# A change to a kernel

A Trainium2 kernel in raw Bass. Each change is traced through the code before it is run; then its result is given, and at the end why.

## The inputs

From the reference program:

~~~python
D_MODEL = 1024
BATCH = 1
SEQ = 256
DEPTH = 1
GLA_HEADS = 4
GLA_DK = 64
GLA_DV = 128
GLA_LOWRANK = 16
GLA_TAU = 16.0
GLA_CHUNK = 64
MOBA_HEADS = 8
MOBA_DH = 64
MOBA_BLOCK = 256
MOBA_TOPK = 3
MOBA_QCHUNK = 128
REL_BUCKETS = 32
REL_MAX_DIST = 128
MEM_LEN = 256
MEM_HEADS = 4
MEM_DH = 128
N_GROUPS = 4
EXPERTS_PER_GROUP = 8
N_EXPERTS = N_GROUPS * EXPERTS_PER_GROUP
TOPK_IN_GROUP = 2
D_EXPERT = 512
MOE_BLOCK = 128
EPS = 1e-6
GLA_QK = GLA_HEADS * GLA_DK
GLA_V = GLA_HEADS * GLA_DV
MOBA_W = MOBA_HEADS * MOBA_DH
MEM_W = MEM_HEADS * MEM_DH
IN_SPLITS = (GLA_QK, GLA_QK, GLA_V, GLA_V, GLA_LOWRANK, MOBA_W, MOBA_W, MOBA_W, D_MODEL, D_MODEL)
D_IN = sum(IN_SPLITS)
SPLIT_POINTS = tuple(sum(IN_SPLITS[:i + 1]) for i in range(len(IN_SPLITS) - 1))
DEPTH_2 = 2
DIFF_HEADS = 4
DIFF_HEAD_DIM = 64
DIFF_WIDTH = DIFF_HEADS * 2 * DIFF_HEAD_DIM
SB_HEADS = 8
SB_HEAD_DIM = 64
SB_WIDTH = SB_HEADS * SB_HEAD_DIM
IN_COLS = 3 * DIFF_WIDTH + 3 * SB_WIDTH + 2 * D_MODEL
def setup_inputs(seed=0):
    out = dict(first_inputs(seed))
    for name, value in second_inputs(seed + 1).items():
        if name != "x":
            out[name + "_2"] = value
    return out
def setup_inputs(seed=0):
    import zlib
    import numpy as np
    out = dict(_drawn_inputs(seed))
    spreads = {}
    factors = {'g_mem': 4.167,
     'g_cross': 3.888,
     'b_gate_2': 8.0,
     'diff_subln_2': 4.814,
     'norm_ffn_2': 3.074,
     'norm_final_2': 8.043,
     'g_moe': 3.242,
     'b_router_group': 8.0,
     'b_router_expert': 3.523}
    for name, (base, spread) in spreads.items():
        noise = np.random.default_rng([zlib.crc32(name.encode()), seed]).standard_normal(out[name].shape)
        drawn = base * np.exp(spread * noise) if base else spread * noise
        out[name] = __import__('jax').numpy.asarray(drawn.astype(out[name].dtype))
    for name, factor in factors.items():
        out[name] = (out[name] * factor).astype(out[name].dtype)
    return out
~~~

## The kernel

This version passes the check below. Parts that the changes do not touch are left out, as marked.

~~~python
import math
from contextlib import ExitStack
import concourse.bass as bass
import numpy as np
from concourse import mybir
F32 = mybir.dt.float32
F32R = mybir.dt.float32r
BF16 = mybir.dt.bfloat16
I32 = mybir.dt.int32
U32 = mybir.dt.uint32
ALU = mybir.AluOpType
ACT = mybir.ActivationFunctionType
AX = mybir.AxisListType.X
P = 128
T = 256
TB = T // P
D = 1024
KT = D // P
EPS = 1e-6
BIG = 1.0e30
HALF = 512
# ... lines 22 to 28 left out
RING = 6
LAYERS = 2
CA = dict(ident=(0, 128), later=(128, 128), earlier=(256, 128), ones=(384, 128), m64=(512, 64), iota=(576, 128))
# ... lines 32 to 44 left out
def constants():
# ... lines 46 to 48 left out
        at, n = table[name]
# ... lines 50 to 75 left out
    bucket = np.where(n < 16, n, np.minimum(large, 31))
    put(CA_W + CB_W, CC, "buckets", ((bucket[None, :] == np.arange(32)[:, None]) & (dist >= 0)[None, :]).astype(np.float32))
    return c
GATE_HALVES = [[] for _ in range(8)]
# ... lines 80 to 87 stand in the diff
    for h in range(2, 8):
        g += [f"mt_{h}"]
        if h + 2 < 8:
            g += [f"ms{h + 2}"]
# ... lines 92 to 98 left out
    first = list(g)
# ... lines 100 to 122 left out
    plan, use = {}, [0] * 8
    bank = 0
    for name in first:
        plan[name] = (bank, use[bank])
        use[bank] += 1
        bank = (bank + 1) % 8
    for i, name in enumerate(["n_moe", "route"] + [f"ht{i}" for i in range(4)] + ["rank"]):
        plan[name] = (i % 4, use[i % 4])
        use[i % 4] += 1
    before_experts = list(use)
    for i in range(4):
        plan[f"acc{i}"] = (4 + i, use[4 + i])
        use[4 + i] += 1
    bank = 0
    for name in second:
        plan[name] = (bank, use[bank])
# ... lines 139 to 150 left out
RAW = 2
assert len(FIRST_CHUNKS) % RAW == 0 and len(LAYER_CHUNKS) % RAW == 0
GROUPS = 3 * PAIRS
CHUNK = {}
LAST_GROUP = {}
for _i, (_name, _g) in enumerate(FIRST_CHUNKS):
    CHUNK[_name] = (_i % RAW, _i // RAW)
    LAST_GROUP[_name] = _g
for _l in range(LAYERS):
    for _i, (_name, _g) in enumerate(LAYER_CHUNKS):
# ... lines 161 to 169 stand in the diff
        def sb(name, shape, dt=F32):
            return ctx.enter_context(nc.sbuf_tensor(name, shape, dt))
        def sem(name):
            return ctx.enter_context(nc.semaphore(name))
        tail_hn = sb("tail_hn", [P, 4096])
        tail, hn = tail_hn[:, 0:2048], tail_hn[:, 2048:4096].rearrange("p (k n) -> p k n", k=KT)
        xres = sb("xres", [P, KT, T])
# ... lines 177 to 179 left out
        SQ = sb("SQ", [P, 2048])
        TMP = sb("TMP", [P, 1536])
        sm = sb("sm", [P, 96])
        cnt = sb("cnt", [P, 1], I32)
        with ExitStack() as over:
            hx, G, SZ, KV, ring = (over.enter_context(nc.sbuf_tensor(n, [P, w], F32)) for n, w in (
# ... lines 186 to 190 left out
            ring = ring[:, :].rearrange("p (s n) -> p s n", s=RING)
        hnr = sb("hnr", [P, 2, KT, T], F32R)
        Gr = sb("Gr", [P, 6144], F32R)
        SKr = sb("SKr", [P, 6144], F32R)
        sb("raw_space", [P, RAW * 4096])
        parts = sb("parts", [P, 4, 4096], F32R)
        ps = [ctx.enter_context(nc.psum_tensor(f"bank{i}", [P, HALF], F32)) for i in range(8)]
        hankel_dram = nc.dram_tensor("hankel_rows", (8, 384), F32, kind="Internal").ap()
        def view(t, at, *dims):
            n = int(np.prod(dims))
            v = t[:, at:at + n]
            if len(dims) == 2:
                return v.rearrange("p (a b) -> p a b", b=dims[1])
            if len(dims) == 3:
                return v.rearrange("p (a b c) -> p a b c", b=dims[1], c=dims[2])
            return v
# ... lines 207 to 209 left out
        ident, later, earlier, ones, m64, iota = (const(ca, CA, n) for n in CA)
        rope, cosT, sinT, causal, strict = (const(cb, CB, n) for n in CB)
        eps_col, eps2_col = sm[:, 0:1], sm[:, 92:93]
        both_gains, both_weight = gcol[:, NROWS:NROWS + 8], sm[:, 76:84]
        def gain(name, k):
            at, n = ROWS[name]
            return gcol[:, at + k:at + k + 1]
        wide = [ring[:, s, :].rearrange("p (k n) -> p k n", k=8) for s in range(RING)]
# ... lines 218 to 222 left out
        def part(chunk, which):
            name = chunk.split(".")[0]
            k = 4 if name.startswith(("down", "proj")) else 8
            return parts[:, 2 * (SPLIT.index(chunk) % 2) + which, :].rearrange("p (k n) -> p k n", k=k)
        hn_parts = (hnr[:, 0], hnr[:, 1])
# ... lines 228 to 238 stand in the diff
        grows = G[0:NROWS, 1024:1152]
        bias = view(tail, 0, 8, T)
        kc, vc = view(KV, 0, 4, T), view(KV, 1024, TB, HALF)
        qg, kg, vg, rg = view(G, 0, 2, T), view(G, 512, 2, T), view(G, 1024, TB, HALF), view(G, 2048, 4, T)
        qm, km, vm = view(G, 3072, 4, T), view(G, 4096, 4, T), view(G, 5120, TB, HALF)
# ... lines 244 to 246 left out
        walr, wau = view(cb, 0, KT, 16), cb[0:16, 128:384]
        wr, brow = view(cb, 384, KT, 36), cb[:, 672:708]
# ... lines 249 to 272 left out
        ahead, ahead4 = TMP[:, 1024:1088], TMP[:, 1088:1096]
        zero, ones_b, later_b = (TMP[:, at:at + n].bitcast(BF16) for at, n in ((1104, 68), (1172, 64), (1236, 64)))
        def small(at, n):
            return view(rt, at, TB, n)
# ... lines 277 to 283 stand in the diff
        od = dq
        p1 = [KV[:, 384 * i:384 * i + 384] for i in range(2)]
        p2 = [KV[:, 768 + 384 * i:768 + 384 * i + 384] for i in range(2)]
        lbeta = [tail[:, 384 * i:384 * i + 384] for i in range(2)]
# ... lines 288 to 290 left out
        bank_full = [sem(f"bank_full{i}") for i in range(8)]
        bank_free = [sem(f"bank_free{i}") for i in range(8)]
        slot_landed = [sem(f"slot_landed{i}") for i in range(RAW)]
        store_landed = [sem(f"store_landed{i}") for i in range(5)]
        over_landed = [sem(f"over_landed{i}") for i in range(3)]
        tail_landed, const_in, rows_in, mem_in, x_in, bias_in, small_in, router_in, cb_in, lam_in = (
            sem(n) for n in ("tail_landed", "const_in", "rows_in", "mem_in", "x_in", "bias_in", "small_in",
                             "router_in", "cb_in", "lam_in"))
        urow_masked, urow_stored, hankel_in = sem("urow_masked"), sem("urow_stored"), sem("hankel_in")
        high_made, low_made, down_used = sem("high_parts_made"), sem("low_parts_made"), sem("down_chunk_used")
        hn_high, hn_split, z_high, z_split = sem("hn_high"), sem("hn_split"), sem("z_high"), sem("z_split")
        hid_high, hid_split = sem("hid_high"), sem("hid_split")
        first_high, first_split, second_high = sem("first_out_high"), sem("first_out_split"), sem("second_out_high")
        hid_silu, hid_scaled = sem("hid_silu"), sem("hid_scaled")
        last_landed = [sem(f"last_down_landed{i}") for i in range(2)]
        first_landed, weight_ready, weight_root = sem("first_half_landed"), sem("weight_ready"), sem("weight_root")
        xg_ready, xg_high, xg_split = sem("x_by_gain"), sem("x_by_gain_high"), sem("x_by_gain_split")
        dve_chain, act_chain = sem("dve_chain"), sem("act_chain")
        eps_ready, sq_ready, h_ready = sem("eps_ready"), sem("sq_ready"), sem("h_ready")
        gla_softplus, gla_diffs, gla_exps, gla_scaled = (sem(n) for n in ("gla_softplus", "gla_diffs", "gla_exps", "gla_scaled"))
        hsq_ready, og_ready, merged_ready = sem("hsq_ready"), sem("og_ready"), sem("merged_ready")
        logit_ready, exp_ready, prob_ready = sem("logit_ready"), sem("exp_ready"), sem("prob_ready")
        z_sig, rotated = sem("z_sigmoid"), sem("rotated")
# ... lines 314 to 319 stand in the diff
        lam_sums, lam_exps, out_done = sem("lam_sums"), sem("lam_exps"), sem("out_done")
        moe_sems = []
        for tag in ("", "over_"):
            moe_sems.append({n: sem(tag + n) for n in (
                "used", "gather_done", "guT_done", "selT_done",
                "gu_a", "gu_d", "silu_made", "sel_made", "selw_made", "xe_out", "hidT_out", "selT_out", "y_out")})
        def b(name):
            return ps[PLAN[name][0]]
        def full(eng, name):
            eng.wait_ge(bank_full[PLAN[name][0]], PLAN[name][1] + 1)
        def room(eng, name):
            if PLAN[name][1]:
                eng.wait_ge(bank_free[PLAN[name][0]], PLAN[name][1])
        def fin(ins, name):
            ins.then_inc(bank_full[PLAN[name][0]], 1)
        def emptied(eng, name):
            eng.wait_ge(bank_free[PLAN[name][0]], PLAN[name][1] + 1)
        def freed(ins, name):
            ins.then_inc(bank_free[PLAN[name][0]], 1)
        def used(eng, name):
            if name.startswith("down"):
                eng.wait_ge(down_used, 5 * int(name[-1]) + int(name[4]) + 1)
            else:
# ... lines 343 to 349 stand in the diff
        def _(sp):
            w_in, w_in2 = a["w_in"][0], a["w_in_2"]
# ... lines 352 to 358 stand in the diff
            def cols(w, at, n=HALF):
                return w[:, at:at + n].rearrange("(k p) n -> p k n", p=P)
            def rows4(w, at=0):
                return w[at:at + 512, :].rearrange("(k p) n -> p k n", p=P)
            def fetch(slot, dst, src, k, first=None):
                h = k // 2
                sp.dma_start(dst[:, 0:h], src[:, 0:h]).then_inc(first or slot_landed[slot], 16)
                sp.dma_start(dst[:, h:k], src[:, h:k]).then_inc(slot_landed[slot], 16)
            def released(name):
                i = ALL_CHUNKS.index(name)
                before = ALL_CHUNKS[i - RAW] if i >= RAW else None
                if before in SPLIT:
                    sp.wait_ge(low_made, 2 * SPLIT.index(before) + 2)
                elif before:
                    used(sp, before)
            offs = dict(qk=0, v=512, r=1024, qm=1552, km=2064, vm=2576, zg0=3088, zg1=3600, zm0=4112, zm1=4624)
            for i, (name, _) in enumerate(FIRST_CHUNKS):
                slot = i % RAW
# ... lines 377 to 388 stand in the diff
                    fetch(slot, tall[slot], rows4(a["w_co"][0]), 4)
            def fill(pair, part_of, store, landed_sem, late_sem=None, slots=(0, 1)):
                for j in slots:
                    w = a["w_exp_down"][0][2 * pair + j] if part_of == 2 else (a["w_exp_gate"], a["w_exp_up"])[j][0][2 * pair + part_of]
                    k = 4 if part_of == 2 else 8
                    to, src = stores[store][j].rearrange("p (k n) -> p k n", k=k), w.rearrange("(p k) n -> p k n", p=P)
                    if late_sem is None:
                        sp.dma_start(to, src).then_inc(landed_sem, 16)
                    else:
                        sp.dma_start(to[:, 0:k // 2], src[:, 0:k // 2]).then_inc(landed_sem, 16)
                if late_sem is not None:
                    for j in range(2):
                        src = a["w_exp_down"][0][2 * pair + j].rearrange("(p k) n -> p k n", p=P)
                        sp.dma_start(stores[store][j].rearrange("p (k n) -> p k n", k=4)[:, 2:4], src[:, 2:4]).then_inc(late_sem, 16)
# ... lines 403 to 415 left out
            for g in range(STORES, GROUPS - 1):
                sp.wait_ge(m["used"], g - STORES + 1)
                fill(g // 3, g % 3, g % STORES, store_landed[g % STORES])
            sp.wait_ge(m["used"], GROUPS - STORES)
            fill(PAIRS - 1, 2, (GROUPS - 1) % STORES, *last_landed)
            sp.wait_ge(count_ready, 1)
            most = sp.value_load(cnt[0:1, 0:1], min_val=0, max_val=T)
            with sp.If(most > SLOTS):
                o = moe_sems[1]
                sp.wait_ge(m["used"], GROUPS)
                for j in range(3):
                    fill(0, j, j, over_landed[j])
                with sp.Fori(1, OVER_PASSES * PAIRS) as i:
                    for j in range(3):
                        sp.wait_ge(o["used"], i * 3 + (j - 2))
                        fill(i % PAIRS, j, j, over_landed[j])
                sp.wait_ge(o["used"], OVER_PASSES * GROUPS)
            sp.wait_ge(m["used"], GROUPS - 4)
            for l in range(LAYERS):
                off2 = dict(dq=0, dk=512, dv=1024, sq=1536, sk=2048, sv=2560, ga0=3072, ga1=3584, gb0=4096, gb1=4608)
                for i, (name, _) in enumerate(LAYER_CHUNKS):
                    slot = i % RAW
# ... lines 438 to 447 left out
                    elif name[:3] == "ffn":
                        j = int(name[3:])
                        w = a["w_ffn_in_2"][l]
                        for half in range(2):
                            sp.dma_start(wide[slot][:, :, 256 * half:256 * half + 256],
                                         cols(w, FFN * half + 256 * j, 256)).then_inc(slot_landed[slot], 16)
                    else:
                        fetch(slot, tall[slot], rows4(a["w_ffn_out_2"][l], 512 * int(name[4:])), 4)
                    if name == "down0":
                        full(sp, f"pb3.{l}")
                        sp.dma_start(tail_w, a["w_ffn_out_2"][l][2560:2816, :].rearrange("(k p) n -> p k n", p=P)).then_inc(tail_landed, 16)
            for tb in range(TB):
                emptied(sp, f"yt{2 * tb}")
                emptied(sp, f"yt{2 * tb + 1}")
                sp.dma_start(out[0, tb * P:(tb + 1) * P, :], y_out[:, tb, :]).then_inc(out_done, 16)
            sp.wait_ge(out_done, 32)
        @block.gpsimd
        def _(pool):
# ... lines 466 to 469 left out
            pool.dma_start(hankel, bass.AP(hankel_dram.tensor, 0, [[1, P], [384, 8], [1, T]])).then_inc(hankel_in, 16)
# ... lines 471 to 475 left out
        def _(pe):
            mm, tr = nc.tensor.matmul, nc.tensor.transpose
            def linear_f(chunk, src, names, h_at, first=0):
                landed(pe, chunk)
                w = wide[CHUNK[chunk][0]]
                for j, name in enumerate(names):
                    room(pe, name)
                    for half in range(2):
                        mt = 2 * (first + j) + half
                        for k in range(KT):
                            if mt == 0:
                                pe.wait_ge(h_ready, h_at + k + 1)
                            m = mm(b(name)[:, T * half:T * half + T], w[:, k, P * mt:P * mt + P], src[:, k, :],
                                   start=k == 0, stop=k == KT - 1)
                    fin(m, name)
            PASSES = ((0, 1), (0, 0), (1, 0))
            def ready(chunk, k, nk=8):
                if k % (nk // 2) == 0:
                    pe.wait_ge(low_made, 2 * SPLIT.index(chunk) + k // (nk // 2) + 1)
            def split_tile(chunk, src, name, mt):
                half = mt % 2
# ... lines 497 to 502 left out
                               start=k == 0 and i == 0, stop=k == KT - 1 and i == 2)
                if half:
                    fin(m, name)
            def split_by_turns(chunk, src, names, fresh):
# ... lines 507 to 513 stand in the diff
                            ready(chunk, k)
                            for i, (ws, xs) in enumerate(PASSES):
                                m = mm(b(names[mt // 2])[:, at:at + T], part(chunk, ws)[:, k, P * mt:P * mt + P], src[xs][:, k, :],
                                       start=mt % 2 == 0 and k == 0 and i == 0, stop=mt % 2 == 1 and k == KT - 1 and i == 2,
                                       skip_group_check=True)
                        if j == 3 and mt % 2:
                            fin(m, names[mt // 2])
            def split_f(chunk, src, names, fresh=None):
                for j, name in enumerate(names):
                    if j == 0 and fresh:
                        split_by_turns(chunk, src, [name], fresh)
                    else:
                        split_tile(chunk, src, name, 2 * j)
                        split_tile(chunk, src, name, 2 * j + 1)
            def hn_fresh(name):
                return hn_split, 4 * SPLIT_NORMS.index(name)
# ... lines 530 to 551 stand in the diff
                if name in ADDED:
                    pe.wait_ge(sq_added, 3 * ADDED.index(name) + 3)
                for k in range(2 if name in ADDED else KT):
                    if name not in ADDED and k % 2 == 0:
                        pe.wait_ge(sq_ready, 4 * NORMS.index(name) + k // 2 + 1)
                    m = mm(b(name)[:, 0:T], ones, SQ[:, T * k:T * k + T], start=k == 0, stop=k == (1 if name in ADDED else KT - 1))
                fin(m, name)
            def to_features(src, names, skip_room=False):
                for j, name in enumerate(names):
                    room(pe, name)
                    for kk in range(2):
                        for tb in range(TB):
                            m = tr(b(name)[:, kk * T + tb * P:kk * T + tb * P + P],
                                   src[:, tb, (2 * j + kk) * P:(2 * j + kk + 1) * P], ident)
                    fin(m, name)
            pe.wait_ge(const_in, 16)
            pe.wait_ge(rows_in, 16)
            m = tr(b("gains")[:, 0:NROWS], grows, ident[0:NROWS, 0:NROWS])
# ... lines 570 to 585 stand in the diff
                m = mm(b(f"bj{j}")[:, :], rev, hankel[:, 2 * j:2 * j + 2, :], start=True, stop=True)
                fin(m, f"bj{j}")
            split_f("qk", hn_parts, ["qk0", "qk1"], hn_fresh("n_mix"))
            pe.wait_ge(small_in, 32)
# ... lines 590 to 702 left out
            def merge_out(sfx, chunks, second, n):
                for chunk, src, names in ((chunks[0] + sfx, first_parts, "pa"), (chunks[1] + sfx, second_parts, "pb")):
                    for j in range(4):
                        name = f"{names}{j}{sfx}"
                        room(pe, name)
                        for half in range(2):
                            mt = 2 * j + half
                            for k in range(4):
# ... lines 711 to 715 left out
                                for i, (ws, xs) in enumerate(PASSES):
                                    m = mm(b(name)[:, T * half:T * half + T], part(chunk, ws)[:, k, P * mt:P * mt + P],
                                           src[xs][:, k, :], start=k == 0 and i == 0, stop=k == 3 and i == 2)
                        fin(m, name)
# ... lines 720 to 728 stand in the diff
                    m = mm(b(f"cs{h}")[:, T * tb:T * tb + T], qc[:, h, P * tb:P * tb + P], kc[:, h, :], start=True, stop=True)
                fin(m, f"cs{h}")
            emptied(pe, "cq0")
            emptied(pe, "cq1")
# ... lines 733 to 757 left out
            cross_out(3)
            for h in range(4):
                emptied(pe, f"co{h}")
            landed(pe, "co")
# ... lines 762 to 768 stand in the diff
                return m
            def token_sums(name, ks, first, last):
                for k in ks:
                    for tb in range(TB):
# ... lines 773 to 775 left out
            pe.wait_ge(router_in, 64)
# ... lines 777 to 791 left out
            pe.wait_ge(sq_ready, 4 * NORMS.index("n_moe") + 4)
# ... lines 793 to 836 left out
            def pair(s, n, g, store_of, landed_of, first=False, last=False):
# ... lines 838 to 866 left out
                for kk in range(4):
                    if last and kk % 2 == 0:
                        pe.wait_ge(last_landed[kk // 2], 32)
                    for c in range(4):
                        half, e = c // 2, c % 2
# ... lines 872 to 919 left out
                    split_tile("dq" + x, z_parts, "dq1" + x, 2)
                    split_tile("dq" + x, z_parts, "dq1" + x, 3)
# ... lines 922 to 1037 left out
            pe.wait_ge(sq_added, 3 * ADDED.index("n_last") + 2)
            token_sums("n_last", (0, 1), True, False)
            pe.wait_ge(sq_ready, 4 * NORMS.index("n_last") + 4)
# ... lines 1041 to 1043 left out
        def _(act):
            A = nc.scalar.activation
            chain = [0]
            def link(ins):
# ... lines 1048 to 1059 stand in the diff
                n = dst.shape[-1] if len(dst.shape) == 3 else None
                src = b(name)[:, :] if n is None else b(name)[:, :].rearrange("p (a b) -> p a b", b=n)
                freed(A(dst, src, func, scale=scale), name)
            def take_permuted(name, dst, k, part_of, scale):
                n = HALF // k
# ... lines 1065 to 1067 left out
            def two(t, j):
                return t[:, 2 * j:2 * j + 2, :]
            def norm_squares(name, src, made=None, beside=None):
                for j in range(4):
                    if made:
                        emptied(act, made[j])
                    A(two(view(SQ, 0, KT, T), j), two(src, j), ACT.Square).then_inc(sq_ready, 1)
                    if beside:
                        beside(j)
            def norm_root(name):
                full(act, name)
                if NORMS.index(name) and name != "n_final":
                    act.wait_ge(h_ready, 8 * NORMS.index(name))
                to = ffn_root if name.startswith("n_ffn") else final_root if name == "n_final" else root
                freed(A(to, b(name)[:, 0:T], ACT.Sqrt, bias=eps2_col if name == "n_attn.0" else eps_col, scale=1.0 / D), name)
            def head_roots(names):
                for i, name in enumerate(names):
# ... lines 1085 to 1092 stand in the diff
                if r >= 2 and chunk not in ("dq.0", "dk.0"):
                    used(act, SPLIT[r - 2])
                for i in halves:
                    A(parts[:, 2 * (r % 2), 2048 * i:2048 * i + 2048], ring[:, CHUNK[chunk][0], 2048 * i:2048 * i + 2048],
                      ACT.Copy).then_inc(high_made, 1)
            def hn_highs(name, tiles=range(4)):
                for j in tiles:
                    act.wait_ge(h_ready, 8 * NORMS.index(name) + 2 * j + 2)
                    A(two(hn_parts[0], j), two(hn, j), ACT.Copy).then_inc(hn_high, 1)
            def z_highs(n):
# ... lines 1103 to 1120 stand in the diff
            take("qk0", qg, scale=64 ** -0.5)
            take("qk1", kg)
            high("r")
            high("qm")
# ... lines 1125 to 1127 left out
            A(t1, t1, ACT.Ln, bias=1.0).then_inc(gla_softplus, 1)
# ... lines 1129 to 1135 left out
            for i, (src, scale) in enumerate(((dmid, 1), (dmid, -1), (dlast, -1), (bcum, 1))):
                A(ex[i], src, ACT.Exp, scale=scale / 16.0).then_inc(gla_exps, 1)
# ... lines 1138 to 1150 left out
            def first_highs(n, o):
                act.wait_ge(og_ready, n + 1)
                for i in range(2):
                    A(two(first_parts[0], i), two(o, i), ACT.Copy).then_inc(first_high, 1)
            def second_highs(name, i):
                full(act, name)
                A(second_parts[0][:, i, :], b(name)[:, 0:T], ACT.Copy).then_inc(second_high, 1)
# ... lines 1158 to 1198 left out
            def cross_exp(h):
# ... lines 1200 to 1202 left out
                for tb in range(TB):
                    last = A(cprob[h][:, tb, :], b(f"cs{h}")[:, T * tb:T * tb + T], ACT.Exp, bias=nm(i, tb),
                             scale=P ** -0.5, accum_out=sums(i, tb))
# ... lines 1206 to 1248 left out
            for j in range(4):
                full(act, f"acc{j}")
                for half in range(2):
                    last = A(z_parts[0][:, 2 * j + half, :], b(f"acc{j}")[:, T * half:T * half + T], ACT.Copy,
                             scale=both_gains[:, 2 * j + half:2 * j + half + 1])
# ... lines 1254 to 1256 left out
            for j in range(4):
                act.wait_ge(xg_split, j + 1)
                for half in range(2):
                    last = A(SQ[:, T * (2 * j + half):T * (2 * j + half) + T], b(f"acc{j}")[:, T * half:T * half + T], ACT.Square,
                             scale=both_weight[:, 2 * j + half:2 * j + half + 1])
                last.then_inc(sq_ready, 1)
            high("dk.0")
            for l in range(LAYERS):
# ... lines 1265 to 1302 left out
                def gates(names, z, g0, row):
                    for j, name in enumerate(names):
                        full(act, name)
                        for half in range(2):
                            last = A(z[:, 2 * (g0 + j) + half, :], b(name)[:, T * half:T * half + T], ACT.Identity,
                                     bias=gain("b_gate_2", 16 * l + row + 2 * (g0 + j) + half))
# ... lines 1309 to 1369 left out
                for j in range(11):
# ... lines 1371 to 1373 left out
                    A(two(hid_parts[0], j), hid_raw[j % 3], ACT.Copy).then_inc(hid_high, 1)
# ... lines 1375 to 1385 left out
        def _(dve):
            v = nc.vector
            chain = [0]
            def link(ins):
                chain[0] += 1
                ins.then_inc(dve_chain, 1)
                dve.wait_ge(dve_chain, chain[0])
            def two(t, j):
                return t[:, 2 * j:2 * j + 2, :]
            def src_of(name, dst):
                return b(name)[:, :] if len(dst.shape) == 2 else b(name)[:, :].rearrange("p (a b) -> p a b", b=dst.shape[-1])
            def take(name, dst):
                full(dve, name)
                freed(v.tensor_copy(dst, src_of(name, dst)), name)
            def take_scaled(name, dst, by):
                full(dve, name)
                freed(v.tensor_tensor(dst, src_of(name, dst), by, ALU.mult), name)
# ... lines 1403 to 1406 left out
            def norm_apply(name, src, dst, row, at=0):
                emptied(dve, name)
                link(v.reciprocal(root, root))
                for k in range(KT):
                    v.scalar_tensor_tensor(dst[:, k, :], src[:, k, :], gain(row, at + k), root, ALU.mult, ALU.mult).then_inc(h_ready, 1)
                    if name in SPLIT_NORMS and k >= 3 and k % 2:
                        hn_low(name, k // 2 - 1)
                if name in SPLIT_NORMS:
                    hn_low(name, 3)
            def hn_low(name, j):
# ... lines 1417 to 1423 stand in the diff
            def gain_apply(row, at, j, ready=h_ready):
                for k in (2 * j, 2 * j + 1):
                    v.tensor_scalar(hn[:, k, :], xres[:, k, :], gain(row, at + k), None, ALU.mult).then_inc(ready, 1)
            def over_tiles(t):
                return t.rearrange("p (a c) -> p a c", a=1).to_broadcast([P, 2, T])
            def low(chunk, halves=(0, 1), beside=False):
                r = SPLIT.index(chunk)
                for i in halves:
                    if not beside:
                        dve.wait_ge(high_made, 2 * r + i + 1)
                    at = slice(2048 * i, 2048 * i + 2048)
                    v.tensor_tensor(parts[:, 2 * (r % 2) + 1, at], ring[:, CHUNK[chunk][0], at],
                                    parts[:, 2 * (r % 2), at].bitcast(F32), ALU.subtract).then_inc(low_made, 1)
            v.memset(eps2_col, EPS * EPS)
            v.memset(eps_col, EPS).then_inc(eps_ready, 1)
# ... lines 1439 to 1446 stand in the diff
                return gcol[:, at:at + n]
# ... lines 1448 to 1463 stand in the diff
            low("r")
            take("v0", vg[:, 0, :])
            take("v1", vg[:, 1, :])
            full(dve, "alpha")
# ... lines 1468 to 1481 left out
            v.tensor_tensor(chunks(dlast), chunks(bcum), chunks(bcum)[:, :, 63:64].to_broadcast([P, 8, 64]), ALU.subtract).then_inc(gla_diffs, 1)
# ... lines 1483 to 1560 left out
            def first_lows(n, o):
                for i in range(2):
                    dve.wait_ge(first_high, 2 * n + i + 1)
                    v.tensor_tensor(two(first_parts[1], i), two(o, i), two(first_parts[0], i).bitcast(F32), ALU.subtract).then_inc(first_split, 1)
# ... lines 1565 to 1641 left out
            take_scaled("cq0", two(qc, 0), over_tiles(root))
            take_scaled("cq1", two(qc, 1), over_tiles(root))
# ... lines 1644 to 2000 left out
~~~

## The check

Each version is built for the chip and then run in the instruction-level simulator with its race detector on. The run must end, and the outputs must be finite and agree with the reference within bounds. A version can fail by a data race, a semaphore race, a deadlock, NaN or inf, wrong values, a read of memory that it has not written, or a refusal by the build. The simulator fills memory that was never written with NaN and refuses most reads of bytes that still belong to an earlier tile.

## Change 1, to the kernel above

~~~diff
--- before.py
+++ after.py
@@ -80,8 +80,8 @@
 for _i in range(12):
     GATE_HALVES[2 * (_i // 3) + (_i % 3 == 2)].append((("ga2", "ga3", "gb0", "gb1", "gb2", "gb3")[_i // 2], _i % 2))
 def group_plan():
-    g = ["gains", "mt0", "mt1", "mt2", "mt3", "xt0", "xt1", "xt2", "xt3", "n_mem", "bucket",
-         "kc0", "kc1", "n_mix", "vc0", "vc1", "bj0", "bj1", "bj2", "bj3"]
+    g = ["gains", "mt0", "mt1", "mt2", "mt3", "bucket", "kc0", "kc1", "xt0", "xt1", "xt2", "xt3", "n_mem",
+         "vc0", "n_mix", "mr", "vc1", "bj0", "bj1", "bj2", "bj3"]
     g += ["qk0", "qk1", "alr", "v0", "v1", "alpha", "r0", "r1", "qm0", "qm1", "km0", "km1", "vm0", "vm1"]
     g += ["kt", "ms0", "ae", "ao", "ms1", "ke", "ko", "zg0", "mt_0", "oe", "oo", "ie", "io", "ms2"]
     g += ["gn0", "gn1", "mo0", "mt_1", "ms3", "zg1"]
@@ -161,9 +161,9 @@
         CHUNK[f"{_name}.{_l}"] = (_i % RAW, len(FIRST_CHUNKS) // RAW + _l * len(LAYER_CHUNKS) // RAW + _i // RAW)
         LAST_GROUP[f"{_name}.{_l}"] = f"{_g}.{_l}"
 ALL_CHUNKS = list(CHUNK)
-SPLIT = [n for n in ALL_CHUNKS if not n.startswith(("ckv", "cq", "co"))]
-NORMS = ["n_mem", "n_mix", "n_cross", "n_moe", "n_attn.0", "n_final", "n_ffn.0", "n_attn.1", "n_ffn.1", "n_last"]
-ADDED = ["n_mix", "n_cross", "n_attn.0", "n_final", "n_ffn.0", "n_attn.1", "n_ffn.1", "n_last"]
+SPLIT = [n for n in ALL_CHUNKS if not n.startswith(("cq", "co"))]
+NORMS = ["n_mix", "n_cross", "n_moe", "n_attn.0", "n_final", "n_ffn.0", "n_attn.1", "n_ffn.1", "n_last"]
+ADDED = ["n_mem", "n_mix", "n_cross", "n_attn.0", "n_final", "n_ffn.0", "n_attn.1", "n_ffn.1", "n_last"]
 SPLIT_NORMS = ["n_mix", "n_attn.0", "n_ffn.0", "n_attn.1", "n_ffn.1"]
 def build(nc, a, out):
     with ExitStack() as ctx:
@@ -228,11 +228,11 @@
         z_parts = (view(SKr, 2048, KT, T), view(SKr, 0, KT, T))
         hid_parts = (view(Gr, 0, FT, T), view(SKr, 0, FT, T))
         hid_raw = [view(TMP, 512 * i, 2, T) for i in range(3)]
-        root = TMP[:, 0:T]
+        root, mem_root = TMP[:, 0:T], TMP[:, T:2 * T]
         ffn_root, final_root = SQ[:, 1024:1280], SQ[:, 0:256]
         mem_tok = hn[:, :, :].rearrange("p a b -> p (a b)").rearrange("p (a b) -> p a b", a=2)
         x_tok = view(G, 4096, 2, 1024)
-        mem_f, mem_n = view(SZ, 0, KT, T), view(G, 2048, KT, T)
+        mem_parts = (view(Gr, 2048, KT, T), view(SKr, 0, KT, T))
         hankel = view(SZ, 2048, 8, T)
         rev, buckets, urow = G[:, 0:128], G[0:32, 128:512], G[0:8, 512:896]
         relb = G[0:32, 896:904]
@@ -277,7 +277,7 @@
         d4, e4, oh4, same4, nth4, off4 = (small(8 * i, 4) for i in range(6))
         near, near2, same, nth, oh1, oh2 = (small(64 + 64 * i, 32) for i in range(6))
         gm, m1, m2, dm, ex2, pg, w1, w2 = (small(448 + 2 * i, 1) for i in range(8))
-        tok_root = sm[:, 84:86]
+        tok_root, mem_tok_root = sm[:, 84:86], sm[:, 86:88]
         lam_s, lam_e, lam, subs = sm[:, 64:68], sm[:, 68:72], sm[:, 72:74], sm[:, 74:75]
         dq, dk, dv = view(G, 0, 4, T), view(G, 1024, 4, T), view(G, 2048, TB, HALF)
         bq, bk, bv = view(G, 3072, 4, T), view(G, 4096, 4, T), view(G, 5120, TB, HALF)
@@ -314,6 +314,8 @@
         route_diff, route_exp, mask_ready, keys_ready, count_ready = (sem(n) for n in (
             "route_diff", "route_exp", "mask_ready", "keys_ready", "count_ready"))
         sq_added = sem("squares_added")
+        first_mem_landed, mem_high, mem_root_ready, mem_tok_ready = (
+            sem(n) for n in ("first_mem_half_landed", "mem_high", "mem_root_ready", "mem_tok_root_ready"))
         sq_summed, tok_root_ready, masks_made = sem("sq_summed"), sem("tok_root_ready"), sem("masks_made")
         blank, passed, iota_moved = sem("blank"), sem("passed"), sem("iota_moved")
         sb_logs, sb_rem, sb_exp, sb_prob = (sem(n) for n in ("sb_logs", "sb_rem", "sb_exp", "sb_prob"))
@@ -343,7 +345,7 @@
                 full(eng, LAST_GROUP[name])
         def landed(eng, name):
             slot, use = CHUNK[name]
-            short = 16 if (slot, use) >= CHUNK["dq.0"] and slot == CHUNK["dq.0"][0] else 0
+            short = sum(16 for n in ("ckv_k", "dq.0") if slot == CHUNK[n][0] and use >= CHUNK[n][1])
             eng.wait_ge(slot_landed[slot], 32 * (use + 1) - short)
         block = ctx.enter_context(nc.Block())
         @block.sync
@@ -352,7 +354,6 @@
             sp.dma_start(ca[:, :], a["consts"][:, 0:CA_W]).then_inc(const_in, 16)
             sp.dma_start(grows, a["gains"]).then_inc(rows_in, 16)
             sp.dma_start(mem_tok, a["mem"][0].rearrange("(t p) n -> p t n", p=P)).then_inc(mem_in, 16)
-            sp.dma_start(x_tok, a["x"][0].rearrange("(t p) n -> p t n", p=P)).then_inc(x_in, 16)
             sp.dma_start(relb, a["rel_bias"][:, :]).then_inc(bias_in, 16)
             sp.dma_start(rev, a["consts"][:, CA_W + CB_W:CA_W + CB_W + 128]).then_inc(bias_in, 16)
             sp.dma_start(buckets, a["consts"][0:32, CA_W + CB_W + 128:CA_W + CB_W + 512]).then_inc(bias_in, 16)
@@ -377,12 +378,23 @@
                 released(name)
                 if name in offs:
                     fetch(slot, wide[slot], cols(w_in, offs[name]), 8)
+                    if name == "qk":
+                        sp.dma_start(walr, w_in[:, 1536:1552].rearrange("(k p) n -> p k n", p=P)).then_inc(small_in, 16)
+                        sp.dma_start(wau, a["w_alpha_up"][0]).then_inc(small_in, 16)
+                    if name == "vm":
+                        sp.dma_start(wr[:, :, 0:4], a["w_router_group"][0].rearrange("(k p) n -> p k n", p=P)).then_inc(router_in, 16)
+                        sp.dma_start(wr[:, :, 4:36], a["w_router_expert"][0].rearrange("(k p) n -> p k n", p=P)).then_inc(router_in, 16)
+                        sp.dma_start(brow[:, 0:4], bass.AP(a["b_router_group"].tensor, 0, [[0, P], [1, 4]])).then_inc(router_in, 16)
+                        sp.dma_start(brow[:, 4:36], bass.AP(a["b_router_expert"].tensor, 0, [[0, P], [1, 32]])).then_inc(router_in, 16)
                 elif name in ("proj_gla", "proj_moba"):
                     fetch(slot, tall[slot], rows4(a["w_" + name][0]), 4)
                 elif name in ("out0", "out1"):
                     fetch(slot, wide[slot], cols(a["w_out"][0], HALF * (name == "out1")), 8)
                 elif name in ("ckv_k", "ckv_v"):
-                    fetch(slot, wide[slot], cols(a["w_ckv"][0], HALF * (name == "ckv_v")), 8)
+                    if name == "ckv_v":
+                        sp.dma_start(x_tok, a["x"][0].rearrange("(t p) n -> p t n", p=P)).then_inc(x_in, 16)
+                    fetch(slot, wide[slot], cols(a["w_ckv"][0], HALF * (name == "ckv_v")), 8,
+                          first_mem_landed if name == "ckv_k" else None)
                 elif name == "cq":
                     fetch(slot, wide[slot], cols(a["w_cq"][0], 0), 8)
                 else:
@@ -507,7 +519,10 @@
                 for name in names:
                     room(pe, name)
                 for j in range(4):
-                    pe.wait_ge(fresh[0], fresh[1] + j + 1)
+                    if fresh:
+                        pe.wait_ge(fresh[0], fresh[1] + j + 1)
+                    else:
+                        emptied(pe, f"mt{j}")
                     for mt in range(2 * len(names)):
                         at = T * (mt % 2)
                         for k in (2 * j, 2 * j + 1):
@@ -530,22 +545,16 @@
             def group_f(chunk, name, j):
                 split_tile(chunk, hn_parts, name, 2 * j)
                 split_tile(chunk, hn_parts, name, 2 * j + 1)
-            def split_t(chunk, names):
+            def split_t(chunk, names, src=hn_parts, between=None):
                 for tb, name in enumerate(names):
+                    if tb and between:
+                        between()
                     room(pe, name)
                     for k in range(KT):
                         ready(chunk, k)
                         for i, (xs, ws) in enumerate(PASSES):
-                            m = mm(b(name)[:, :], hn_parts[xs][:, k, P * tb:P * tb + P], part(chunk, ws)[:, k, :],
+                            m = mm(b(name)[:, :], src[xs][:, k, P * tb:P * tb + P], part(chunk, ws)[:, k, :],
                                    start=k == 0 and i == 0, stop=k == KT - 1 and i == 2)
-                    fin(m, name)
-            def linear_t(chunk, src, names):
-                landed(pe, chunk)
-                w = wide[CHUNK[chunk][0]]
-                for tb, name in enumerate(names):
-                    room(pe, name)
-                    for k in range(8):
-                        m = mm(b(name)[:, :], src[:, k, P * tb:P * tb + P], w[:, k, :], start=k == 0, stop=k == 7)
                     fin(m, name)
             def norm_sum(name):
                 room(pe, name)
@@ -570,16 +579,22 @@
             fin(m, "gains")
             pe.wait_ge(mem_in, 16)
             to_features(mem_tok, [f"mt{j}" for j in range(4)])
-            pe.wait_ge(x_in, 16)
-            to_features(x_tok, [f"xt{j}" for j in range(4)])
-            norm_sum("n_mem")
             pe.wait_ge(bias_in, 48)
             room(pe, "bucket")
             m = mm(b("bucket")[0:8, 0:384], relb, buckets, start=True, stop=True)
             fin(m, "bucket")
-            linear_f("ckv_k", mem_n, ["kc0", "kc1"], h_at=0)
-            norm_sum("n_mix")
-            linear_t("ckv_v", mem_n, ["vc0", "vc1"])
+            split_by_turns("ckv_k", mem_parts, ["kc0", "kc1"], None)
+            pe.wait_ge(x_in, 16)
+            to_features(x_tok, [f"xt{j}" for j in range(4)])
+            norm_sum("n_mem")
+            def turn_mem_root():
+                norm_sum("n_mix")
+                room(pe, "mr")
+                pe.wait_ge(mem_root_ready, 1)
+                for tb in range(TB):
+                    m = tr(b("mr")[:, P * tb:P * tb + P], mem_root[:, P * tb:P * tb + P], ident)
+                fin(m, "mr")
+            split_t("ckv_v", ["vc0", "vc1"], mem_parts, turn_mem_root)
             pe.wait_ge(hankel_in, 16)
             for j in range(4):
                 room(pe, f"bj{j}")
@@ -720,9 +735,9 @@
                 split_f("out0" + sfx, z_parts, ["ou0" + sfx, "ou1" + sfx], (z_split, 4 * n))
                 split_f("out1" + sfx, z_parts, ["ou2" + sfx, "ou3" + sfx])
             merge_out("", ["proj_gla", "proj_moba"], "mo", 0)
-            linear_f("cq", hn, ["cq0"], h_at=16)
+            linear_f("cq", hn, ["cq0"], h_at=8 * NORMS.index("n_cross"))
             norm_sum("n_cross")
-            linear_f("cq", hn, ["cq1"], h_at=16, first=1)
+            linear_f("cq", hn, ["cq1"], h_at=8 * NORMS.index("n_cross"), first=1)
             def cross_scores(h):
                 room(pe, f"cs{h}")
                 for tb in range(TB):
@@ -762,7 +777,7 @@
             w = tall[CHUNK["co"][0]]
             def route_logits(ks):
                 for k in ks:
-                    pe.wait_ge(h_ready, 24 + k + 1)
+                    pe.wait_ge(h_ready, 8 * NORMS.index("n_moe") + k + 1)
                     for tb in range(TB):
                         m = mm(b("route")[:, 36 * tb:36 * tb + 36], hn[:, k, P * tb:P * tb + P], wr[:, k, :],
                                start=k == 0 and tb == 0, stop=k == KT - 1, skip_group_check=True)
@@ -1048,12 +1063,6 @@
                 chain[0] += 1
                 ins.then_inc(act_chain, 1)
                 act.wait_ge(act_chain, chain[0])
-            act.dma_start(walr, a["w_in"][0][:, 1536:1552].rearrange("(k p) n -> p k n", p=P)).then_inc(small_in, 16)
-            act.dma_start(wau, a["w_alpha_up"][0]).then_inc(small_in, 16)
-            act.dma_start(wr[:, :, 0:4], a["w_router_group"][0].rearrange("(k p) n -> p k n", p=P)).then_inc(router_in, 16)
-            act.dma_start(wr[:, :, 4:36], a["w_router_expert"][0].rearrange("(k p) n -> p k n", p=P)).then_inc(router_in, 16)
-            act.dma_start(brow[:, 0:4], bass.AP(a["b_router_group"].tensor, 0, [[0, P], [1, 4]])).then_inc(router_in, 16)
-            act.dma_start(brow[:, 4:36], bass.AP(a["b_router_expert"].tensor, 0, [[0, P], [1, 32]])).then_inc(router_in, 16)
             act.wait_ge(eps_ready, 1)
             def take(name, dst, scale=1.0, func=ACT.Copy):
                 full(act, name)
@@ -1085,8 +1094,6 @@
                     full(act, name)
                     freed(A(hroot[:, 2 * i:2 * i + 2, :], b(name)[:, :].rearrange("p (a b) -> p a b", b=T), ACT.Sqrt,
                             bias=eps_col, scale=1.0 / P), name)
-            for j in range(4):
-                take(f"mt{j}", two(mem_f, j))
             def high(chunk, halves=(0, 1)):
                 r = SPLIT.index(chunk)
                 landed(act, chunk)
@@ -1103,18 +1110,27 @@
                 for j in range(4):
                     act.wait_ge(merged_ready, 4 * n + j + 1)
                     A(two(z_parts[0], j), two(z1, j), ACT.Copy).then_inc(z_high, 1)
-            norm_squares("n_mem", mem_f, [f"mt{j}" for j in range(4)])
-            norm_root("n_mem")
+            emptied(act, "gains")
             act.wait_ge(weight_ready, 1)
             A(both_weight, both_weight, ACT.Sqrt, bias=eps_col).then_inc(weight_root, 1)
+            for j in range(4):
+                full(act, f"mt{j}")
+                for half in range(2):
+                    k = 2 * j + half
+                    A(mem_parts[0][:, k, :], b(f"mt{j}")[:, T * half:T * half + T], ACT.Copy, scale=gain("g_mem", k))
+                A(SQ[:, 512 * j:512 * j + 512], b(f"mt{j}")[:, :], ACT.Square).then_inc(mem_high, 1)
+            landed(act, "ckv_k")
+            A(parts[:, 0, 2048:4096], ring[:, CHUNK["ckv_k"][0], 2048:4096], ACT.Copy).then_inc(high_made, 2)
+            high("ckv_v")
+            full(act, "n_mem")
+            freed(A(mem_root, b("n_mem")[:, 0:T], ACT.Sqrt, bias=eps_col, scale=1.0 / D), "n_mem")
             norm_squares("n_mix", xres, [f"xt{j}" for j in range(4)])
-            take("kc0", two(kc, 0))
-            take("kc1", two(kc, 1))
+            high("qk")
             norm_root("n_mix")
             hn_highs("n_mix")
-            high("qk")
-            take("vc0", vc[:, 0, :])
-            take("vc1", vc[:, 1, :])
+            act.wait_ge(mem_tok_ready, 1)
+            for tb in range(TB):
+                take(f"vc{tb}", vc[:, tb, :], scale=mem_tok_root[:, tb:tb + 1])
             for j in range(4):
                 take(f"bj{j}", two(bias, j))
             high("v")
@@ -1417,7 +1433,10 @@
                 dve.wait_ge(hn_high, 4 * SPLIT_NORMS.index(name) + j + 1)
                 v.tensor_tensor(two(hn_parts[1], j), two(hn, j), two(hn_parts[0], j).bitcast(F32), ALU.subtract).then_inc(hn_split, 1)
             def add_squares(name, j):
-                dve.wait_ge(sq_ready, 4 * NORMS.index(name) + j + 1)
+                if name == "n_mem":
+                    dve.wait_ge(mem_high, j + 1)
+                else:
+                    dve.wait_ge(sq_ready, 4 * NORMS.index(name) + j + 1)
                 if j > 1:
                     dve.wait_ge(sq_added, 3 * ADDED.index(name) + j - 1)
                 v.tensor_tensor(SQ[:, 0:512], SQ[:, 512 * j:512 * j + 512], SQ[:, 0:512], ALU.add).then_inc(sq_added, 1)
@@ -1439,8 +1458,6 @@
             v.memset(urow, -BIG).then_inc(urow_masked, 1)
             full(dve, "gains")
             freed(v.tensor_copy(gcol[:, 0:NROWS], b("gains")[:, 0:NROWS]), "gains")
-            for j in range(4):
-                take(f"xt{j}", two(xres, j))
             emptied(dve, "gains")
             def gains_of(row):
                 at, n = ROWS[row]
@@ -1448,16 +1465,39 @@
             first_attn = gains_of("norm_attn_2")[:, 0:8]
             v.tensor_tensor(both_gains, gains_of("g_final"), first_attn, ALU.mult)
             v.tensor_tensor(both_weight, gains_of("g_final"), gains_of("g_final"), ALU.mult).then_inc(weight_ready, 1)
-            norm_apply("n_mem", mem_f, mem_n, "g_mem")
+            dve.wait_ge(first_mem_landed, 16)
+            link(v.tensor_copy(parts[:, 0, 0:2048], ring[:, CHUNK["ckv_k"][0], 0:2048]))
+            low("ckv_k", [0], beside=True)
+            for j in range(4):
+                dve.wait_ge(mem_high, j + 1)
+                for half in range(2):
+                    k = 2 * j + half
+                    last = v.scalar_tensor_tensor(mem_parts[1][:, k, :], b(f"mt{j}")[:, T * half:T * half + T], gain("g_mem", k),
+                                                  mem_parts[0][:, k, :].bitcast(F32), ALU.mult, ALU.subtract)
+                freed(last, f"mt{j}")
             full(dve, "bucket")
             dve.wait_ge(urow_masked, 1)
             freed(v.tensor_copy(urow[:, 0:T], b("bucket")[0:8, 0:T]), "bucket")
+            low("ckv_k", [1])
+            for j in range(1, 4):
+                add_squares("n_mem", j)
+            low("ckv_v")
+            for j in range(4):
+                take(f"xt{j}", two(xres, j))
+            emptied(dve, "n_mem")
+            v.reciprocal(mem_root, mem_root).then_inc(mem_root_ready, 1)
             for j in range(1, 4):
                 add_squares("n_mix", j)
+            dve.wait_ge(mem_root_ready, 1)
+            take_scaled("kc0", two(kc, 0), over_tiles(mem_root))
+            take_scaled("kc1", two(kc, 1), over_tiles(mem_root))
+            low("qk")
+            full(dve, "mr")
+            v.tensor_copy(mem_tok_root, b("mr")[:, 0:2 * P:P]).then_inc(mem_tok_ready, 1)
+            dve.wait_ge(mem_tok_ready, 1)
             for j in range(4):
                 emptied(dve, f"xt{j}")
             norm_apply("n_mix", xres, hn, "g_mix")
-            low("qk")
             low("v")
             full(dve, "alr")
             freed(v.tensor_copy(alr, b("alr")[0:16, 0:T]), "alr")
~~~

### Trace

1. Hunks in order.
   - Plan list: mem groups regrouped, `mr` added.
   - SPLIT gains ckv_k and ckv_v; NORMS loses n_mem; ADDED gains it.
   - `mem_root` = TMP[:, 256:512]; `mem_parts` on Gr 2048 and SKr 0; `mem_tok_root` = sm 86:88.
   - Four new semaphores; `landed` subtracts 16 on slot 0 from `ckv_k` on, and 16 more from `dq.0` on, for the split first halves.
   - SP: x, walr, wau and router loads move; ckv_k's first half signals `first_mem_landed`.
   - PE: `split_by_turns` accepts no `fresh`; `split_t` gains `src` and `between`; `linear_t` goes; K, V and the `mr` transposes are re-sequenced; h_ready bases become computed.
   - ACT: small DMAs leave; mem highs and squares, ckv highs, and V scaled by `mem_tok_root`.
   - DVE: ckv lows, mem lows, mem sums, K scaled by `mem_root`, copy from `mr`.

2. Bank plan, counted by hand, one bank per name modulo 8. First trip: gains 0, mt0 to mt3 1 to 4, bucket 5, kc0 6, kc1 7. Second: xt0 to xt3 0 to 3, n_mem 4, vc0 5, n_mix 6, mr 7. Third: vc1 0, bj0 to bj3 1 to 4, qk0 5, qk1 6, alr 7. Fourth: v0 0, v1 1, alpha 2, r0 3, r1 4, qm0 5, qm1 6, km0 7. So bank 7 holds kc1 (use 0), mr (use 1), alr (use 2), km0 (use 3).

3. Weight landing. ckv_k is on slot 0, use 0. Its first half adds 16 to `first_mem_landed` and its second adds 16 to `slot_landed[0]`. `landed` waits 32*(0+1) - 16 = 16. The next use waits 48, which is 16 + 32. The counts agree, and no early completion can fill one wait from another chunk because `released` gates the refill.

4. Splitting ckv_k. DVE waits `first_mem_landed` 16, copies to parts[:, 0, 0:2048], uses `link` to wait for its own write, then subtracts, making low_made 1. ACT copies the upper half with `then_inc(high_made, 2)`. `low("ckv_k", [1])` waits 2*0+1+1 = 2, which is met. ckv_v follows with high_made 3 and 4. PE's `ready` waits 1 and 2 for ckv_k. For qk, r = 2, and `used(act, "ckv_k")` guards reuse of parts pair 0.

5. Mem features. ACT waits for gains to be emptied, scales mt_j into part 0, squares, and increments `mem_high`. DVE waits `mem_high` j+1 before reading the same bank, so ACT and DVE do not collide there. DVE frees mt_j on its last subtraction, and PE's `emptied(pe, f"mt{j}")` gates the matmul. Could PE read a part too early? The free comes from the last write of the pair on DVE, and the ACT part precedes it through `mem_high`.

6. Squares. n_mem is ADDED index 0: j = 1, 2, 3 bring sq_added to 3, with j = 2 waiting 1 and j = 3 waiting 2. `norm_sum("n_mem")` waits 3. ACT rewrites SQ for n_mix only after `full(act, "n_mem")`, so the sum has been read. n_mix then waits 3*1+3 = 6. The h_ready bases are n_mix 0, n_cross 8 and n_moe 16, from the new NORMS.

7. Does the middle of the sequence circle? PE finishes kc0 and kc1, transposes x, and sums n_mem. ACT takes the root and DVE inverts it, giving mem_root_ready 1. DVE adds n_mix squares, then `take_scaled` frees kc0 (bank 6) and kc1 (bank 7). PE's n_mix needs bank_free[6] >= 1; `mr` needs bank_free[7] >= 1. Both arrive. vc0 needs bucket freed, which happened before the n_mem sum. No cycle so far.

8. The `mr` group. PE does `room(pe, "mr")`, two transposes of `mem_root`, and `fin(m, "mr")`, making bank_full[7] 2. DVE does `full(dve, "mr")`, then `v.tensor_copy(mem_tok_root, b("mr")[:, 0:2 * P:P]).then_inc(mem_tok_ready, 1)`. The slice gives columns 0 and 128, so [128, 2], legal for a PSUM read into SBUF. The increment goes to `mem_tok_ready`, not through `freed`.

9. Does another line release bank 7 for `mr`? The following DVE lines are `dve.wait_ge(mem_tok_ready, 1)`, the xt `emptied` waits, `norm_apply`, `low("v")`, and the alr copy. ACT only waits `mem_tok_ready` and takes vc0 and vc1, in banks 5 and 0. PE only fills `mr`. The hunk's 39 new lines are all printed, so no free hides among them, and the name is new, so unchanged lines cannot mention it.

10. The consequence. bank_free[7] stands at 1 after kc1. `room` for alr waits for 2, its use number. PE's alr lines are left out, but if they use `room` PE stops there. DVE would then stop at `full(dve, "alr")`, whose free is what could raise the count.

11. If alr were written without `room`, its free would bring the count to 2. km0, use 3, is filled by a split matmul group and would wait for 3; only km0's own consumer could raise it further. The shortage is permanent, so every later `room` or `emptied` on bank 7 is one short.

12. Remaining places. PE gets past vc1 (bank 0, xt0 freed), bj0 to bj3 (banks 1 to 4, all freed by `take` or the n_mem root), qk0 (vc0 freed by ACT) and qk1 (n_mix freed). `mem_root` is ordered by `mem_root_ready` for its PE and DVE readers. `mem_tok_root` is ordered for ACT by `mem_tok_ready`. x's transposes wait `x_in`. Other owners of sm 86:88 and the aliasing under Gr and SKr lie in omitted lines; the old mem_f and mem_n used the matching offsets.

13. Weighing. The printed early sequence is ordered up to qk. The missing release of `mr` is certain on every schedule and stalls PE at bank 7's next tenant, with DVE, ACT and SP waiting behind it. Forecast: the run never ends, a deadlock around alr.

Verdict before the run: it deadlocks (chance of passing: 3 in 100).

### Result

The version deadlocked.

~~~text
DeadlockException: Deadlock detected!
simulate(): machine quiescent with 59 timeline(s) still parked — deadlock:
  core 0 I-11081: parked on SemWait { wait: SyncWait { sync_type: semaphore, id: 101, ant_name: Some("bank_full1"), wait_mode: sem_ge_imm, wait_value: Some(4), wait_reg: None }, receive_overhead_ns: 8 }
  core 0 I-12332: parked on SemWait { wait: SyncWait { sync_type: semaphore, id: 107, ant_name: Some("bank_full7"), wait_mode: sem_ge_imm, wait_value: Some(3), wait_reg: None }, receive_overhead_ns: 7 }
[cut]
~~~

## Trying a fix

Steps 8 to 10 found it: nothing frees `mr`. The wait for `bank_full7` at 3 is the one for `alr`, use 2. The wait for `bank_full1` at 4 is for `v1`, use 3, likely ACT's `used` in `high("qm")`. The message is cut after these two.

~~~diff
--- before.py
+++ after.py
@@ -1129,5 +1129,5 @@
             norm_root("n_mix")
             hn_highs("n_mix")
-            act.wait_ge(mem_tok_ready, 1)
+            emptied(act, "mr")
             for tb in range(TB):
                 take(f"vc{tb}", vc[:, tb, :], scale=mem_tok_root[:, tb:tb + 1])
@@ -1494,6 +1494,6 @@
             low("qk")
             full(dve, "mr")
-            v.tensor_copy(mem_tok_root, b("mr")[:, 0:2 * P:P]).then_inc(mem_tok_ready, 1)
-            dve.wait_ge(mem_tok_ready, 1)
+            freed(v.tensor_copy(mem_tok_root, b("mr")[:, 0:2 * P:P]), "mr")
+            emptied(dve, "mr")
             for j in range(4):
                 emptied(dve, f"xt{j}")
~~~

The copy now raises `bank_free[7]` from 1 to 2, which `room` for `alr` needs and which also tells ACT that `mem_tok_root` is written. DVE waits for that count before its later `alr` free, so the next increment is ordered after the counted ones. `mem_tok_ready` stays declared but idle. The main risk is a fault past `alr` that the stall hid, such as aliasing of `mem_parts` or `mem_root` in left-out lines. Chance of passing: 80 in 100.

The patched version deadlocked.

~~~text
DeadlockException: Deadlock detected!
simulate(): machine quiescent with 18 timeline(s) still parked — deadlock:
  core 0 I-11268: parked on SemWait { wait: SyncWait { sync_type: semaphore, id: 113, ant_name: Some("bank_free5"), wait_mode: sem_ge_imm, wait_value: Some(13), wait_reg: None }, receive_overhead_ns: 8 }
  core 0 I-11270: parked on DeviceAcquire { device: Engine { engine: Activation, component: WAIT_STAGE }, role: OTHER, parts: DeviceParts { mask: 65535, mode: 0 } }
  core 0 I-11272: parked on DeviceAcquire { device: Engine { engine: Activation, component: WAIT_STAGE }, role: OTHER, parts: DeviceParts { mask: 65535, mode: 0 } }
  core 0 I-11274: parked on DeviceAcquire { device: Engine { engine: Activation, component: WAIT_STAGE }, role: OTHER, parts: DeviceParts { mask: 65535, mode: 0 } }
[cut]
~~~

### A second try, on top of the first

The first fault is gone: ACT has passed `high("qm")`, and a fault it hid shows. ACT waits for `bank_free5` at 13, use 12, index 8*12+5 = 101 of the first plan. The message is cut. The waits queued behind it, spaced by two, fit `norm_squares`, likely for `n_moe` on the four output groups 101 to 104. The added name `mr` moved them from banks 4 to 7 onto 5, 6, 7 and 0. But `n_moe` is planned in fixed bank 0 by `i % 4`, so its `room` now waits for the last of the four. PE likely asks for that room before filling the first. The old rotation has to return for all later names. `mr` can share bank 7 with `vc1`, use 1 then 2, without turning the rotor; moving the fixed groups would also disturb the experts' banks.

~~~diff
--- before.py
+++ after.py
@@ -126,5 +126,5 @@
         plan[name] = (bank, use[bank])
         use[bank] += 1
-        bank = (bank + 1) % 8
+        bank = (bank + (name != "mr")) % 8
     for i, name in enumerate(["n_moe", "route"] + [f"ht{i}" for i in range(4)] + ["rank"]):
         plan[name] = (i % 4, use[i % 4])
~~~

Names after `mr` regain their former banks, with only bank 7's uses one higher. PE now waits before `vc1` for DVE's copy of `mr`, and the printed DVE lines before that copy need nothing from `vc1`, so no cycle forms. ACT frees `vc1` only after the `mr` release, which keeps `bank_free[7]` ordered. The risk is that the location of the stall rests on left-out lines, or that aliasing there was hidden. Chance of passing: 77 in 100.

The patched version passed the check.

The pass confirms the release of `mr` and the cure of both stalls; the patched version was not run on a chip. Where PE asks for the room of `n_moe`, and which groups hold 101 to 104, remain guesses at left-out lines. "The old rotation has to return for all later names" claims too much: the pass shows that this suffices. That moving the fixed groups would "disturb the experts' banks" is unproven: `acc0` to `acc3` keep banks 4 to 7. `vc1` now waits for DVE's copy.

## Why change 1 failed

Two rules decide the case. The first comes from the kernel's `room`: a group with use n needs n releases of its bank. A read counts as a release only through `freed`, and `mem_tok_ready` is no substitute. Before the change every name in this part of the plan had a consumer that released it.

The second rule concerns the plan's order. PE must not ask for the room of one group while the bank's earlier tenant still waits for PE to fill it. The names in `first` rotate over eight banks, but `n_moe` to `rank` start at fixed bank 0. A net gain of one name in `first` therefore shifts which groups stand before them. The old length likely kept the last output groups off bank 0; their lines and PE's order there are left out. The pass bears out that the shift was at fault.

A chip would be harmed too (not run): the Trainium skill's page on debugging hangs names unsatisfiable semaphore waits as a usual cause of kernel hangs.

The trace in hindsight. The forecast of a deadlock around `alr` was right, and by the real cause of the first stall. Steps 8 to 10 decided it. The doubt in steps 10 and 11 over whether `alr` uses `room` is settled by the unfilled `alr`; step 11's other branch did not arise.

A second fault lay behind it, which the trace missed. Step 2 counted the banks only up to `km0` and did not follow the added name to the seam where `n_moe` starts at bank 0.

Step 9 is false in one count: "The hunk's 39 new lines". 39 is the hunk's whole new side; 14 are context and 25 are added. The search result stands.

Step 12 left the aliasing under Gr and SKr and the other owners of sm 86:88 open. The patched version keeps those placements and passes the check.

To carry over. When a change adds a name to a rotating PSUM bank plan, check that the bank's free semaphore is incremented once after the last read of the group; a private semaphore that orders the data does not let the bank's next group in. Then follow the rotation to its end: one more name moves every later group of the rotation, and a group in a fixed bank may get an earlier tenant that PE has yet to fill.
